# A change to a kernel

A Trainium2 kernel in raw Bass. Each change is traced through the code before it is run; then its result is given, and at the end why.

## The inputs

From the reference program:

~~~python
D_MODEL = 1024
BATCH = 1
SEQ = 1024
DEPTH = 1
D_MIX = 2 * D_MODEL
GLA_HEADS = 4
GLA_DV = D_MIX // 2
GLA_DK = GLA_DV // 2
GLA_HEAD_K = GLA_DK // GLA_HEADS
GLA_HEAD_V = GLA_DV // GLA_HEADS
GLA_GATE_RANK = 16
GLA_GATE_TAU = 16.0
GLA_CHUNK = 64
SSD_DINNER = D_MIX - GLA_DV
SSD_HEADDIM = 64
SSD_HEADS = SSD_DINNER // SSD_HEADDIM
SSD_GROUPS = 2
SSD_HPG = SSD_HEADS // SSD_GROUPS
SSD_STATE = 64
SSD_CONV = 4
SSD_CHUNK = 64
SSD_CONV_DIM = SSD_DINNER + 2 * SSD_GROUPS * SSD_STATE
IN_SIZES = (GLA_DK, GLA_DK, GLA_DV, GLA_DV, GLA_GATE_RANK, SSD_DINNER, SSD_CONV_DIM, SSD_HEADS)
D_IN_PROJ = GLA_DK * 2 + GLA_DV * 2 + GLA_GATE_RANK + SSD_DINNER + SSD_CONV_DIM + SSD_HEADS
MEM_LEN = 256
MEM_HEADS = 4
MEM_HEAD_DIM = D_MODEL // MEM_HEADS
PEER_HEADS = 8
PEER_N_KEYS = 128
PEER_EXPERTS = PEER_N_KEYS * PEER_N_KEYS
PEER_KEY_DIM = 128
PEER_HALF = PEER_KEY_DIM // 2
PEER_TOPK = 16
PEER_BLOCK = 64
DEEPNORM_ALPHA = (2.0 * DEPTH) ** 0.25
LN_EPS = 1e-5
~~~

The reference program's inputs, by name, type and shape:

~~~text
x: float32 [1, 1024, 1024]
mem: float32 [1, 256, 1024]
w_in: float32 [1, 1024, 5408]
gla_wg2: float32 [1, 16, 512]
gla_bg: float32 [1, 512]
gla_norm_g: float32 [1, 256]
ssd_conv_w: float32 [1, 4, 1280]
ssd_conv_b: float32 [1, 1280]
ssd_dt_bias: float32 [1, 16]
ssd_a_log: float32 [1, 16]
ssd_d: float32 [1, 16]
ssd_norm_g: float32 [1, 1024]
w_out: float32 [1, 2048, 1024]
ln1_g: float32 [1, 1024]
ln1_b: float32 [1, 1024]
ca_wq: float32 [1, 1024, 1024]
ca_wk: float32 [1, 1024, 1024]
ca_wv: float32 [1, 1024, 1024]
ca_wo: float32 [1, 1024, 1024]
ln2_g: float32 [1, 1024]
ln2_b: float32 [1, 1024]
peer_wq: float32 [1, 1024, 1024]
peer_keys: float32 [1, 2, 128, 64]
peer_u: float32 [1, 16384, 1024]
peer_v: float32 [1, 16384, 1024]
ln3_g: float32 [1, 1024]
ln3_b: float32 [1, 1024]
~~~

## The kernel

This version passes the check below. Parts that the changes do not touch are left out, as marked.

~~~python
from contextlib import ExitStack
import math
import concourse.bass as bass
from concourse import mybir
F32 = mybir.dt.float32
F32R = mybir.dt.float32r
U32 = mybir.dt.uint32
BF16 = mybir.dt.bfloat16
ALU = mybir.AluOpType
ACT = mybir.ActivationFunctionType
AX = mybir.AxisListType.X
P = 128
SEQ = 1024
D = 1024
TILES = SEQ // P
# ... lines 16 to 19 left out
PHEADS = 8
NKEYS = 128
TOPK = 16
PICKS = PHEADS * TOPK
LAG = TOPK + 4
U_RING = 5
V_RING = 8
QUAD = 32
# ... lines 28 to 74 left out
def allocators(nc, ctx):
    def sb(name, shape, dt):
        return ctx.enter_context(nc.sbuf_tensor(name, shape, dt))
    def psum(name, shape, dt):
        return ctx.enter_context(nc.psum_tensor(name, shape, dt))
# ... lines 80 to 84 left out
def rounded(nc, name, shape):
    with nc.sbuf_tensor(name, shape, F32R) as twin:
# ... lines 87 to 96 left out
def memory_views(shared):
    arena, arena2 = shared["arena"], shared["arena2"]
    split = "p (k n) -> p k n"
    return dict(mem_sb=arena[:, 0:KC * MEM].rearrange(split, k=KC),
# ... lines 101 to 103 left out
                h1=arena[:, 9 * D:10 * D])
def project_inputs(nc, a, scanT_dram, nat_dram, scalars, shared):
    with ExitStack() as ctx:
# ... lines 107 to 163 left out
        with nc.Block() as block:
# ... lines 165 to 220 left out
            def _(pool):
                def split_tr(i, j):
# ... lines 223 to 230 left out
                    pool.tensor_tensor(w_tr_l[j][:, :, :], w_tr[j][:, :, :], w_tr_h[j][:, :, :].bitcast(F32),
                                       ALU.subtract).then_inc(tr_split, 1)
                def split_nat(kind, half):
# ... lines 234 to 241 left out
                    pool.tensor_tensor(w_nat_l[half][:, :, :], w_nat[:, :, :], w_nat_h[half][:, :, :].bitcast(F32),
                                       ALU.subtract).then_inc(nat_split, 1)
# ... lines 244 to 247 left out
                pool.tensor_tensor(w_low_l, w_low[:, :, :], w_low_h.bitcast(F32), ALU.subtract).then_inc(w_low_split, 1)
# ... lines 249 to 253 left out
                for b in range(NTR - 4, NTR):
# ... lines 255 to 258 left out
                    else:
                        last = pool.tensor_tensor(w_nat_l[0][:, ks, :], w_nat[:, ks, :],
                                                  w_nat_h[0][:, ks, :].bitcast(F32), ALU.subtract)
# ... lines 262 to 270 left out
            def _(pe):
                def product(to, stationary, moving, early=False):
                    terms = ((0, 0), (0, 1), (1, 0))
                    for k in range(KC):
                        if early:
                            pe.wait_ge(x_split, 2 * (k + 1))
                        for n, (p, q) in enumerate(terms):
# ... lines 278 to 418 left out
            def _(dve):
# ... lines 420 to 422 left out
                for k in range(KC):
# ... lines 424 to 426 left out
                    dve.tensor_tensor(x_l[:, k, :], x_raw[k], x_h[:, k, :].bitcast(F32),
                                      ALU.subtract).then_inc(x_split, 1)
# ... lines 429 to 432 left out
                def per_head(row):
                    return row.unsqueeze(1).to_broadcast([P, TILES, HEADS_SSD])
                dve.tensor_tensor(dt_tmp[:, 0, :].rearrange(z3, h=HEADS_SSD),
                                  dt_ps[:, 0:TILES * HEADS_SSD].rearrange(z3, h=HEADS_SSD),
                                  per_head(small_rows[:, 0, :]), ALU.add).then_inc(dt_biased, 1)
# ... lines 438 to 443 left out
                dve.scalar_tensor_tensor(dt_tmp[:, 2, :], dt_tmp[:, 0, :], 0.0, dt_tmp[:, 1, :], ALU.max,
                                         ALU.add).then_inc(dve_step, 1)
# ... lines 446 to 449 left out
                dve.scalar_tensor_tensor(a_all[:, :].rearrange(z3, h=HEADS_SSD), dt3, -1.0,
                                         per_head(a_neg[:, :]), ALU.mult, ALU.mult).then_inc(a_ready, 1)
                dve.wait_ge(a_ready, 1)
                dve.tensor_copy(scalars[:, :, 0, :], a_all[:, :].rearrange(z3, h=HEADS_SSD))
                def gate(g):
# ... lines 455 to 458 left out
                    dve.tensor_scalar(t, low_ps[:, :], small_cols[:, g:g + 1], 0.0, ALU.add, ALU.min).then_inc(gate_min, 1)
                    dve.wait_ge(gate_min, g + 1)
                    dve.wait_ge(gate_log, g + 1)
                    dve.tensor_tensor(t, t, conv[g % 2][:, :], ALU.subtract).then_inc(gate_read, 1)
                    dve.wait_ge(gate_read, g + 1)
                    dve.tensor_tensor_scan(t, carry, t, 0.0, ALU.mult, ALU.add).then_inc(gate_sum, 1)
# ... lines 465 to 468 left out
                dve.tensor_scalar(scalars[:, :, 2, :], cs, -1.0, None, ALU.mult)
# ... lines 470 to 472 left out
                dve.tensor_tensor(scalars[:, :, 4, :], scalars[:, :, 5, :], cs, ALU.subtract).then_inc(cs_exp_in, 1)
# ... lines 474 to 476 left out
                dve.tensor_tensor(scalars[:, :, 4, :], scalars[:, :, 4, :], scalars[:, :, 1, :],
                                  ALU.mult)
                dve.wait_ge(staged, NG + NQK)
                for b in range(XBC_BLOCKS):
# ... lines 481 to 484 left out
                    dve.tensor_scalar(conv[j][:, :], padded[j][:, 0:SEQ], taps[:, CONV * b:CONV * b + 1],
                                      small_cols[:, GLA_BLOCKS + CONV * XBC_BLOCKS + b:GLA_BLOCKS + CONV * XBC_BLOCKS + b + 1],
                                      ALU.mult, ALU.add).then_inc(dve_step, 1)
                    for tap in range(1, CONV):
                        dve.wait_ge(dve_step, 3 + 3 * b + tap)
                        last = dve.scalar_tensor_tensor(conv[j][:, :], padded[j][:, tap:tap + SEQ],
                                                        taps[:, CONV * b + tap:CONV * b + tap + 1],
                                                        conv[j][:, :], ALU.mult, ALU.add)
# ... lines 493 to 501 left out
def mix_tokens(nc, a, scanT_dram, nat_dram, scalars, h1_dram, shared):
    with ExitStack() as ctx:
# ... lines 504 to 581 left out
        with nc.Block() as block:
            @block.sync
            def _(sp):
                def load_qkb(t):
                    for w, b0 in enumerate((0, GLA_BLOCKS, 2 * GLA_BLOCKS + XBC_BLOCKS)):
# ... lines 587 to 644 left out
                sp.dma_start(views["h1"], h1_dram[0]).then_inc(shared["h1_loaded"], 16)
# ... lines 646 to 657 left out
            def _(pe):
# ... lines 659 to 678 left out
                def decays(t, s, g):
                    part = f"CS{g}"
                    for c in range(2):
                        pe.matmul(place[part][:, c * 512:(c + 1) * 512], ident16[:, :],
                                  future16[:, :].unsqueeze(1).to_broadcast([P, 4, P]),
                                  start=True, stop=False, skip_group_check=True)
                        for q in range(4):
                            h = 8 * g + 4 * c + q
                            last = pe.matmul(place[part][:, c * 512 + q * P:c * 512 + (q + 1) * P],
                                             scal[:, s, 0, h:h + 1].to_broadcast([P, P]), tri[:, :],
# ... lines 689 to 900 left out
            def _(dve):
# ... lines 902 to 908 left out
                def exponents(t):
                    dve.wait_ge(qkb_loaded, 48 * (t + 1))
                    for lv in range(LEVELS):
                        b, e = pairs(qkb[:, 2, :], lv), pairs(expo[:, lv, :], lv)
                        m = 1 << lv
                        ref = b[:, :, 0, m - 1:m].to_broadcast([P, GLA_BLOCKS * P // (2 * m), m])
                        dve.tensor_tensor(e[:, :, 0, :], ref, b[:, :, 0, :], ALU.subtract)
                        dve.tensor_tensor(e[:, :, 1, :], b[:, :, 1, :], ref, ALU.subtract)
                    b = qkb[:, 2, :].rearrange("p (h u) -> p h u", u=P)
                    dve.tensor_tensor(exp_end[:, :].rearrange("p (h u) -> p h u", u=P),
                                      b[:, :, P - 1:P].to_broadcast([P, GLA_BLOCKS, P]), b,
                                      ALU.subtract).then_inc(expo_in, 1)
                def level_operands(t):
# ... lines 922 to 924 left out
                    for lv in range(LEVELS):
                        e = pairs(expo[:, lv, :], lv)
                        dve.tensor_tensor(pairs(q_lv[:, lv, :], lv)[:, :, 1, :], pairs(qkb[:, 0, :], lv)[:, :, 1, :],
                                          e[:, :, 1, :], ALU.mult)
                        dve.tensor_tensor(pairs(k_lv[:, lv, :], lv)[:, :, 0, :], pairs(qkb[:, 1, :], lv)[:, :, 0, :],
                                          e[:, :, 0, :], ALU.mult)
                    dve.tensor_tensor(q_in[:, :], qkb[:, 0, :], exp_b[:, :], ALU.mult)
                    dve.tensor_tensor(k_end[:, :], qkb[:, 1, :], exp_end[:, :], ALU.mult).then_inc(levels_ready, 1)
                def norm_first(t):
                    dve.wait_ge(made["OUT"], t)
                    dve.wait_ge(x_loaded, 16 * t)
                    dve.scalar_tensor_tensor(x_in[:, :], x_in[:, :], ALPHA, place["OUT"][:, :], ALU.mult,
                                             ALU.add).then_inc(read["OUT"], 1)
# ... lines 938 to 944 left out
                def norm_second(t):
# ... lines 946 to 949 left out
                    dve.tensor_scalar(x_in[:, :], x_in[:, :], moments[:, 0:1], lstd[:, 1:2], ALU.subtract,
                                      ALU.mult).then_inc(norm_step, 1)
                    dve.wait_ge(norm_step, at + 2)
                    dve.tensor_tensor(x_in[:, :], x_in[:, :], ln[:, 0, :], ALU.mult).then_inc(norm_step, 1)
                    dve.wait_ge(norm_step, at + 3)
                    dve.tensor_tensor(x_in[:, :], x_in[:, :], ln[:, 1, :], ALU.add).then_inc(h1_ready, 1)
                def body(t, s):
                    done = [0]
                    def link(ins):
                        done[0] += 1
                        ins.then_inc(dve_step, 1)
                        dve.wait_ge(dve_step, MIX_STEPS * t + done[0])
                    def heads(x, w):
                        return x.rearrange("p (h w) -> p h w", w=w)
                    def each(kind, width, rows=slice(0, P), hs=slice(0, HEADS_SSD)):
                        n = rows.stop - rows.start
                        return scal[rows, s, kind, hs].unsqueeze(2).to_broadcast([n, hs.stop - hs.start, width])
# ... lines 967 to 972 left out
                    dve.tensor_tensor(heads(xdt[:, :], 64), heads(xs[:, :], 64), each(1, 64), ALU.mult)
                    dve.tensor_tensor(heads(xend[:, :], 64), heads(xs[:, :], 64), each(4, 64), ALU.mult)
                    for h in range(GLA_BLOCKS):
                        dve.wait_ge(made[f"L{h}"], t + 1)
                        dve.tensor_tensor(masked[:, :], place[f"L{h}"][:, :],
                                          level_mask[:, :, :].rearrange("p l u -> p (l u)"),
                                          ALU.mult).then_inc(read[f"L{h}"], 1)
                        dve.wait_ge(read[f"L{h}"], t + 1)
                        dve.tensor_reduce(att[:, h, :], masked[:, :].rearrange("p (l u) -> p u l", u=P),
                                          AX, ALU.add).then_inc(att_ready, 1)
                        dve.wait_ge(att_ready, GLA_BLOCKS * t + h + 1)
                    dve.tensor_tensor(heads(skip[:, :], 64), heads(xs[:, :], 64),
                                      d_row[:, :].unsqueeze(2).to_broadcast([P, HEADS_SSD, 64]),
                                      ALU.mult).then_inc(skip_ready, 1)
                    if not final(t):
                        exponents(t + 1)
                    for g in (1, 0):
                        dve.wait_ge(read[f"CS{g}"], t + 1)
                        part = decay[:, 8 * g:8 * g + 8, :]
                        last = dve.tensor_tensor(part, part, place["CB"][:, g * 512:g * 512 + P].unsqueeze(1)
                                                 .to_broadcast([P, 8, P]), ALU.mult)
                    last.then_inc(decay_ready, 1)
                    dve.wait_ge(o_root, t + 1)
                    link(dve.reciprocal(ms[:, 2, 0:4], ms[:, 1, 0:4]))
                    dve.wait_ge(gate_loaded, 32 * (t + 1))
                    for h in range(GLA_BLOCKS):
                        e = slice(h * 256, (h + 1) * 256)
                        last = dve.scalar_tensor_tensor(o_sb[:, e], place["O"][:, e], ms[:, 2, h:h + 1],
                                                        gate_in[:, 0, e], ALU.mult, ALU.mult)
# ... lines 1002 to 1005 left out
                    for h in range(GLA_BLOCKS):
                        e = slice(h * 256, (h + 1) * 256)
                        last = dve.scalar_tensor_tensor(state[:, e], state[:, e], b_last[:, s, h:h + 1],
                                                        place["SN"][:, e], ALU.mult, ALU.add)
# ... lines 1010 to 1015 left out
                    dve.tensor_tensor(heads(y_sb[:, :], 64), heads(place["YO"][:, :], 64), each(3, 64),
                                      ALU.mult).then_inc(read["YO"], 1)
                    dve.wait_ge(read["YO"], t + 1)
                    dve.tensor_tensor(y_sb[:, :], y_sb[:, :], place["YD"][:, :], ALU.add).then_inc(read["YD"], 1)
                    dve.wait_ge(read["YD"], t + 1)
                    dve.tensor_tensor(y_sb[:, :], y_sb[:, :], gate_in[:, 1, :], ALU.mult).then_inc(y_gated, 1)
# ... lines 1022 to 1025 left out
                    for g, rows in enumerate(sides):
                        last = dve.tensor_tensor(heads(hstate[rows, :], 64), heads(hstate[rows, :], 64),
                                                 each(5, 64, rows, slice(8 * g, 8 * g + 8)), ALU.mult)
                    link(last)
                    for g, rows in enumerate(sides):
                        last = dve.tensor_tensor(hstate[rows, :], hstate[rows, :],
                                                 place["HN"][rows, g * 512:(g + 1) * 512], ALU.add)
# ... lines 1033 to 1036 left out
                    link(dve.reciprocal(ms[:, 2, 4:6], ms[:, 1, 4:6]))
                    for g in range(2):
                        e = slice(g * 512, (g + 1) * 512)
                        last = dve.tensor_scalar(y_sb[:, e], y_sb[:, e], ms[:, 2, 4 + g:5 + g], None, ALU.mult)
# ... lines 1041 to 1051 left out
def retrieval_constants(nc, sb, sem):
    return dict(pwq_r=rounded(nc, "pwq_rounded", [P, KC * D]), pwq=sb("pwq", [P, KC, D], F32), keys=sb("keys", [P, NKEYS], F32),
                iota=sb("iota3", [P, NKEYS + TOPK], F32), ln2_r=rounded(nc, "ln2_rounded", [P, 2, D]),
                ln=sb("ln_rows3", [P, 4, D], F32), consts_loaded=sem("consts3_loaded"), pwq_loaded=sem("pwq_loaded"))
def attend_and_retrieve(nc, a, h1_dram, h2_dram, out, shared, kept):
    with ExitStack() as ctx:
# ... lines 1058 to 1064 left out
        u_ring, work, h1, spread_w, vals = carved(shared["arena"], (U_RING * D, 4 * D, D, V_RING * QUAD, 2 * PHEADS * TOPK))
        u_ring = u_ring.rearrange("p (s n) -> p s n", s=U_RING)
        spread_w = spread_w.rearrange("p (s n) -> p s n", s=V_RING)
        vals = vals.rearrange("p (h k) -> p h k", k=TOPK)
        work_r = carved(shared["arena_r"], (U_RING * D, 4 * D))[1]
        v_ring, best = carved(shared["arena2"], (V_RING * D, PHEADS * TOPK))
        v_ring = v_ring.rearrange("p (s n) -> p s n", s=V_RING)
        best = best.rearrange("p (h k) -> p h k", k=TOPK)
        mem_scores_w, mem_values_w = tables[:, 0], tables[:, 1]
        iota16 = iota[:, 0:TOPK]
        row_first = iota[:, NKEYS:NKEYS + TOPK]
# ... lines 1076 to 1082 left out
        pre2 = h1[:, :]
# ... lines 1084 to 1087 left out
        act_u = sb("act_u", [P, 2, TOPK], F32)
        gelu_v = sb("gelu_v", [P, 2, TOPK], F32)
        w_v = sb("w_v", [P, 2, TOPK], F32)
        vidx = sb("vidx", [P, 2 * PHEADS, TOPK], U32)
        bidx = sb("bidx", [P, PHEADS, TOPK], U32)
        vidx_f = vidx[:, :, :].bitcast(F32)
        place_half = (vals[:, PHEADS:2 * PHEADS, :].rearrange("p h k -> p (h k)"), best[:, :, :].rearrange("p h k -> p (h k)"))
        gexp = bidx[:, :, :].bitcast(F32)
        gsum = sb("gsum", [P, PHEADS], F32)
        ginv = sb("ginv", [P, PHEADS], F32)
# ... lines 1098 to 1123 left out
        picksT = h1[:, 0:3 * DT].rearrange("p (w t) -> p w t", w=3)
# ... lines 1125 to 1167 left out
        front_step, pick_step = sem("front_step"), sem("pick_step")
# ... lines 1169 to 1205 left out
        with nc.Block() as block:
            @block.sync
            def _(sp):
                def next_h1(f):
# ... lines 1210 to 1213 left out
                    sp.dma_start(h1[:, :], h1_dram[f]).then_inc(h1_loaded, 16)
# ... lines 1215 to 1282 left out
            def _(pool):
                def gather_u(t, s, n):
                    g = PICKS * t + n
                    if t == 0 and n in (0, FIRST_HEADS * TOPK):
# ... lines 1287 to 1294 left out
                def gather_v(t, s, n):
                    g = PICKS * t + n
                    if t == 0 and n in (0, FIRST_HEADS * TOPK):
# ... lines 1298 to 1315 left out
            def _(pe):
# ... lines 1317 to 1337 left out
                def front(f, s, n):
                    if n == 0:
# ... lines 1340 to 1342 left out
                        to_T(h1).then_inc(h1T_made, 1)
# ... lines 1344 to 1384 left out
                    if 53 <= n < 55:
# ... lines 1386 to 1390 left out
                        for r in range(8 * q, 8 * q + 8):
                            half, h = r // PHEADS, r % PHEADS
# ... lines 1393 to 1397 left out
                def turn_dense():
                    pe.wait_ge(dense_loaded, 16)
                    pe.wait_ge(keyscores_ready, TILES)
                    for e, to in enumerate((small[:, :], wide[:, 0:D])):
# ... lines 1402 to 1406 left out
                    for w, kind in enumerate((idx_v, gates_v, idx)):
# ... lines 1408 to 1437 left out
                def dense_v(i):
# ... lines 1439 to 1442 left out
                    for e in range(DENSE):
                        mine = slice(e * P, (e + 1) * P)
                        w_h, w_l = wT_h[:, i % WEIGHED, mine], wT_l[:, i % HALF_KEYS, mine]
                        for n, (w, v) in enumerate(((w_h, vb_h[:, i % 2, :]), (w_h, vb_l[:, i % STREAM, :]),
# ... lines 1447 to 1514 left out
            def _(act):
                def gelus(t, h):
                    act.wait_ge(dot_done, PICKS * t + TOPK * (h + 1))
                    if PHEADS * t + h >= 2:
                        act.wait_ge(w_ready, PHEADS * t + h - 1)
# ... lines 1520 to 1526 left out
                def spread(t, s, n):
                    h, j = n // TOPK, n % TOPK
                    if j == 0:
                        act.wait_ge(w_ready, PHEADS * t + h + 1)
# ... lines 1531 to 1537 left out
                def front(f, s, n):
# ... lines 1539 to 1570 left out
                    if n == 56:
# ... lines 1572 to 1574 left out
                        for c, half in enumerate((wide[:, 0:D], small[:, :])):
# ... lines 1576 to 1600 left out
                def turned_dense():
                    act.wait_ge(dense_turned, 1)
                    for e, source in enumerate((small[:, :], wide[:, 0:D])):
# ... lines 1604 to 1663 left out
                def body(t, s):
                    for n in range(PICKS):
                        if n % TOPK == 0 and n > 0:
                            gelus(t, n // TOPK - 1)
                        elif n == 0 and t > 0:
                            gelus(t - 1, PHEADS - 1)
# ... lines 1670 to 1675 left out
                        if t == 0 and n == 34:
                            gate_exps(range(FIRST_HEADS, PHEADS), 2)
# ... lines 1678 to 1680 left out
                        for f, c in chunks_at(slot):
                            if c == 33:
                                gate_exps(range(PHEADS), f + 2)
# ... lines 1684 to 1692 left out
                def last(t, s):
                    gelus(t - 1, PHEADS - 1)
# ... lines 1695 to 1699 left out
            def _(dve):
                def dot(t, s, n):
# ... lines 1702 to 1709 left out
                    dve.tensor_tensor_reduce(out=row, in0=row, in1=against, scale=1.0, scalar=0.0,
                                             op0=ALU.mult, op1=ALU.add,
                                             accum_out=act_u[:, (n // TOPK) % 2, n % TOPK:n % TOPK + 1]
                                             ).then_inc(dot_done, 1)
                def weigh(t, s, h):
                    dve.wait_ge(gelu_done, PHEADS * t + h + 1)
                    if h == 0 or (t == 0 and h == FIRST_HEADS):
                        dve.wait_ge(gates_ready, 1 if t + h == 0 else t + 2 if h == 0 else 2)
                    if PHEADS * t + h >= 2:
                        dve.wait_ge(diag_ready, PICKS * t + TOPK * (h - 1))
                    dve.tensor_tensor(w_v[:, h % 2, :], gelu_v[:, h % 2, :], gates_v[:, t % KEPT, h * TOPK:(h + 1) * TOPK],
                                      ALU.mult).then_inc(w_ready, 1)
                def norm_stats(x, which, step, at):
                    for c in range(2):
                        last = dve.bn_stats(stats[:, which, c, :], x[:, c * 512:(c + 1) * 512])
                    last.then_inc(step, 1)
                    dve.wait_ge(step, at)
                    return dve.bn_aggr(moments[:, which, :], stats[:, which, :, :].rearrange("p c s -> p (c s)"))
                def norm_apply(to, x, which, step, at):
                    dve.reciprocal(rstd[:, which:which + 1], std[:, which:which + 1]).then_inc(step, 1)
                    dve.wait_ge(step, at)
                    dve.tensor_scalar(x, x, moments[:, which, 0:1], rstd[:, which:which + 1],
                                      ALU.subtract, ALU.mult).then_inc(step, 1)
                    dve.wait_ge(step, at + 1)
                    dve.tensor_tensor(x, x, ln[:, 2 * which, :], ALU.mult).then_inc(step, 1)
                    dve.wait_ge(step, at + 2)
                    return dve.tensor_tensor(to, x, ln[:, 2 * which + 1, :], ALU.add)
                def norm3_a(turn, y3, total, done, count):
                    at = TAIL_STEPS * (turn - 1)
                    dve.wait_ge(done, count)
                    dve.scalar_tensor_tensor(y3, y3, ALPHA, total, ALU.mult, ALU.add).then_inc(acc_copied, 1)
                    dve.wait_ge(acc_copied, turn)
                    norm_stats(y3, 1, tail_step, at + 1).then_inc(var3_ready, 1)
                def norm3_b(turn, y3):
                    at = TAIL_STEPS * (turn - 1)
                    dve.wait_ge(std3_ready, turn)
                    norm_apply(y3, y3, 1, tail_step, at + 2).then_inc(y3_ready, 1)
                done = {front_step: 0, pick_step: 0}
                def link(ins, step):
                    done[step] += 1
                    ins.then_inc(step, 1)
                    dve.wait_ge(step, done[step])
                def front(f, s, n):
                    if n == 13:
                        dve.wait_ge(att_made, f + 1)
                        link(dve.tensor_reduce(rowmax[:, :], wide[:, 0:D].rearrange("p (h m) -> p h m", m=MEM),
                                               AX, ALU.max), front_step)
                        dve.tensor_scalar(negmax[:, :], rowmax[:, :], -MEM_SCALE, None,
                                          ALU.mult).then_inc(negmax_ready, 1)
                    if n == 16:
                        dve.wait_ge(probs_exp, f + 1)
                        dve.reciprocal(pinv[:, :], psums[:, :]).then_inc(pinv_ready, 1)
                    if n == 31:
                        dve.wait_ge(ca_made, f + 1)
                        link(dve.scalar_tensor_tensor(pre2, h1[:, :], ALPHA, wide[:, 0:D], ALU.mult,
                                                      ALU.add), front_step)
                        norm_stats(pre2, 0, front_step, done[front_step] + 1).then_inc(var2_ready, 1)
                        done[front_step] += 1
                    if n == 34:
                        dve.wait_ge(std2_ready, f + 1)
                        link(dve.reciprocal(rstd[:, 0:1], std[:, 0:1]), front_step)
                        link(dve.tensor_scalar(pre2, pre2, moments[:, 0, 0:1], rstd[:, 0:1], ALU.subtract,
                                               ALU.mult), front_step)
                    if n == 35:
                        link(dve.tensor_tensor(pre2, pre2, ln[:, 0, :], ALU.mult), front_step)
                    if n == 36:
                        dve.tensor_tensor(h2[:, 0, :] if f == 0 else pre2, pre2, ln[:, 1, :],
                                          ALU.add).then_inc(h2_ready, 1)
                def regroup(to, source):
                    for r in range(SIDE):
                        for c in range(SIDE):
                            last = dve.tensor_copy(
                                to[r * QUAD:(r + 1) * QUAD, :].rearrange("p (b c) -> p b c", c=SIDE)[:, :, c],
                                source[c * QUAD:(c + 1) * QUAD, :].rearrange("p (b r) -> p b r", r=SIDE)[:, :, r])
                    return last
                def top_picks(f, c, hs, turn):
                    G, h0, h1 = len(hs), hs[0], hs[-1] + 1
                    picks = slice(h0 * TOPK, h1 * TOPK)
                    where = v_ring[:, V_RING - 1, :] if f == 0 and h0 == 0 else scores
                    size = G * TOPK * TOPK
                    rows = [half * PHEADS + h for half in range(2) for h in hs]
                    quarter = rows[c % 4 * len(rows) // 4:(c % 4 + 1) * len(rows) // 4]
                    side = (c - 21) % 2
# ... lines 1793 to 1798 stand in the diff
                        return where[:, g * CELLS:(g + 1) * CELLS]
                    if 0 <= c < 4:
                        if c == 0:
                            dve.wait_ge(keyscores_ready, f + 1)
                        for q in quarter:
                            last = dve.max(vals[:, q, 0:8], raw(q))
                        if c == 3:
                            link(last, pick_step)
                    if 4 <= c < 8:
                        for q in quarter:
                            last = dve.max_index(vidx[:, q, 0:8], vals[:, q, 0:8], raw(q))
                        if c == 7:
                            link(last, pick_step)
                    if 8 <= c < 12:
                        for q in quarter:
                            last = dve.match_replace(raw(q), vals[:, q, 0:8], raw(q), LEAST)
                        if c == 11:
                            link(last, pick_step)
                    if 12 <= c < 16:
                        for q in quarter:
                            last = dve.max(vals[:, q, 8:16], raw(q))
                        if c == 15:
                            link(last, pick_step)
                    if 16 <= c < 20:
                        for q in quarter:
                            last = dve.max_index(vidx[:, q, 8:16], vals[:, q, 8:16], raw(q))
                        if c == 19:
                            link(last, pick_step)
                    if c == 20:
                        v4 = vals[:, :, :].rearrange("p (c h) k -> p c h k", c=2)
                        cells = where[:, 0:G * CELLS].rearrange("p (h m) -> p h m", m=CELLS)
                        made = 0
                        for first, count, width in BANDS:
                            band = cells[:, :, made:made + count * width].rearrange("p h (i j) -> p h i j", j=width)
                            last = dve.tensor_tensor(
                                band, v4[:, 0, h0:h1, first:first + count].unsqueeze(3).to_broadcast([P, G, count, width]),
                                v4[:, 1, h0:h1, 0:width].unsqueeze(2).to_broadcast([P, G, count, width]), ALU.add)
                            made += count * width
                        link(last, pick_step)
                    if 21 <= c < 23:
                        for g, h in some:
                            last = dve.max(best[:, h, 0:8], cell(g))
                        if c == 22:
                            link(last, pick_step)
                    if 23 <= c < 25:
                        if c == 23 and f > 1:
                            dve.wait_ge(gates_ready, min(f, GATHERED - 1) + 2 - (f < GATHERED))
                        for g, h in some:
                            last = dve.max_index(bidx[:, h, 0:8], best[:, h, 0:8], cell(g))
                        if c == 24:
                            link(last, pick_step)
                    if 25 <= c < 27:
                        for g, h in some:
                            last = dve.match_replace(cell(g), best[:, h, 0:8], cell(g), LEAST)
                        if c == 26:
                            link(last, pick_step)
                    if 27 <= c < 29:
                        for g, h in some:
                            last = dve.max(best[:, h, 8:16], cell(g))
                        if c == 28:
                            link(last, pick_step)
                    if 29 <= c < 31:
                        for g, h in some:
                            last = dve.max_index(bidx[:, h, 8:16], best[:, h, 8:16], cell(g))
                        if c == 30:
                            link(last, pick_step)
                    if c == 31:
                        flat = bidx[:, h0:h1, :].rearrange("p h k -> p (h k)")
                        bits = where[:, 0:4 * G * TOPK].rearrange("p (w n) -> p w n", w=4)
                        bits_u = where[:, 0:4 * G * TOPK].bitcast(U32).rearrange("p (w n) -> p w n", w=4)
                        for w, mask in enumerate((8, 4, 2, 1)):
                            dve.tensor_scalar(bits_u[:, w, :], flat, mask, None, ALU.bitwise_and)
                        dve.tensor_copy(vidx_f.rearrange("p (c h) k -> p c h k", c=2)[:, :, h0:h1, :],
                                        vidx[:, :, :].rearrange("p (c h) k -> p c h k", c=2)[:, :, h0:h1, :])
                        link(dve.tensor_copy(place_half[0][:, picks], flat), pick_step)
# ... lines 1874 to 1906 stand in the diff
                        if f == 0:
                            dve.wait_ge(idx_ready, turn)
                            regroup(idx_v[:, kept_at, picks], idx[:, kept_at, picks]).then_inc(idx_v_ready, 1)
                    if c == 38 and f >= GATHERED:
                        dve.sem_inc(idx_ready, 1)
                    if c == GATES_CHUNK:
                        dve.wait_ge(gate_exp, turn)
                        link(dve.tensor_reduce(gsum[:, h0:h1], gexp[:, h0:h1, :], AX, ALU.add), pick_step)
                        link(dve.reciprocal(ginv[:, h0:h1], gsum[:, h0:h1]), pick_step)
                        gates = gexp if f < GATHERED else (
                            idx[:, kept_at, :].bitcast(F32).rearrange("p (h k) -> p h k", k=TOPK))
                        last = dve.tensor_tensor(gates[:, h0:h1, :], gexp[:, h0:h1, :],
                                                 ginv[:, h0:h1].unsqueeze(2).to_broadcast([P, G, TOPK]), ALU.mult)
                        if f == 0:
                            link(last, pick_step)
                            regroup(gates_v[:, kept_at, picks], gexp.rearrange("p h k -> p (h k)")[:, picks]
                                    ).then_inc(gates_ready, 1)
                        else:
                            last.then_inc(gates_made if f < GATHERED else picks_ready, 1)
                def hots(b, q):
                    turn = b * GROUPS + q
                    if turn == 0:
                        dve.wait_ge(picksT_ready, 1)
                    if turn >= 2:
                        dve.wait_ge(chosen_made, turn - 1)
                    def per_token(w, n):
                        return picksT[:, w, q * TOKENS:(q + 1) * TOKENS].unsqueeze(2).to_broadcast([P, TOKENS, n])
                    def names(first, n):
                        return iota[:, first:first + n].unsqueeze(1).to_broadcast([P, TOKENS, n])
                    dve.tensor_tensor(hot1[:, q % 2, :, :], names(b * HALF_KEYS, HALF_KEYS), per_token(0, HALF_KEYS),
                                      ALU.is_equal).then_inc(hot_step, 1)
                    dve.tensor_tensor(hot2[:, q % 2, :, :], names(0, NKEYS), per_token(1, NKEYS), ALU.is_equal)
                    dve.wait_ge(hot_step, turn + 1)
                    dve.tensor_tensor(hot1[:, q % 2, :, :], hot1[:, q % 2, :, :], per_token(2, HALF_KEYS),
                                      ALU.mult).then_inc(hot_ready, 1)
                def dense_weigh(i):
                    dve.wait_ge(gelu_d_done, i + 1)
                    dve.wait_ge(chosen_ready, GROUPS * (i // HALF_KEYS + 1))
                    at = chosen[:, i % HALF_KEYS, :]
                    dve.tensor_tensor(at, at, gelu_d[:, i % WEIGHED, :], ALU.mult).then_inc(wT_ready, 1)
                    dve.wait_ge(wT_ready, WT_STEPS * i + 1)
                    dve.tensor_copy(wT_h[:, i % WEIGHED, :], at).then_inc(wT_ready, 1)
                    dve.wait_ge(wT_ready, WT_STEPS * i + 2)
                    dve.tensor_tensor(wT_l[:, i % HALF_KEYS, :], at, wT_h[:, i % WEIGHED, :].bitcast(F32),
                                      ALU.subtract).then_inc(wT_ready, 1)
                def dense_low(i):
                    dve.wait_ge(vb_h_ready, i + 1)
                    dve.tensor_tensor(vb_l[:, i % STREAM, :], vb_ring[:, i % STREAM, :], vb_h[:, i % 2, :].bitcast(F32),
                                      ALU.subtract).then_inc(vb_l_ready, 1)
                def dense(tick):
                    b, r = tick // HALF_TICKS, tick % HALF_TICKS
                    if r < GROUP_TICKS:
                        for q in (2 * r, 2 * r + 1):
                            hots(b, q)
                    at, base = r - GROUP_TICKS, b * HALF_KEYS
                    if at in (2, 3):
                        dense_weigh(base + at - 2)
                    elif at >= 4 and at % 2 == 0 and at <= 2 * HALF_KEYS - 2:
                        dense_weigh(base + at // 2)
                    for i in split_at(tick - 1):
                        dense_low(i)
                dve.memset(eps[:, :], LN_EPS).then_inc(consts_loaded, 1)
                for c in range(SIDE):
                    rows = slice(c * QUAD, (c + 1) * QUAD)
                    dve.tensor_copy(comb[rows, :], ident[rows, rows]).then_inc(comb_ready, 1)
                for n in range(FRONT_STAGES):
                    if n == 34:
                        dve.wait_ge(consts_loaded, 49)
                    front(0, 0, n)
                for c in range(CHUNKS):
                    top_picks(0, c, range(FIRST_HEADS), 1)
                def body(t, s):
                    for n in range(PICKS):
                        dot(t, s, n)
                        if t == 0 and 1 <= n <= CHUNKS:
                            top_picks(0, n - 1, range(FIRST_HEADS, PHEADS), 2)
                        if n % TOPK == 2 and n > TOPK:
                            weigh(t, s, n // TOPK - 1)
                        elif n == 2 and t > 0:
                            weigh(t - 1, 1 - s, PHEADS - 1)
# ... lines 1987 to 1993 left out
                        for f, c in chunks_at(slot):
                            top_picks(f, c, range(PHEADS), f + 2)
# ... lines 1996 to 2004 left out
                def last(t, s):
                    weigh(t - 1, 1 - s, PHEADS - 1)
# ... lines 2007 to 2009 left out
def program(nc, a, out):
    scanT = nc.dram_tensor("scanT_dram", (2 * GLA_BLOCKS + XBC_BLOCKS + GLA_BLOCKS, P, SEQ), F32).ap()
    nat = nc.dram_tensor("nat_dram", (3, TILES, P, D), F32).ap()
    h1 = nc.dram_tensor("h1_dram", (TILES, P, D), F32).ap()
    h2 = nc.dram_tensor("h2_dram", (TILES, P, D), F32).ap()
    with ExitStack() as ctx:
        sb, psum, sem = allocators(nc, ctx)
        shared = shared_memory(nc, sb, sem)
        with ExitStack() as inner:
            scalars = inner.enter_context(nc.sbuf_tensor("scalars", [P, TILES, KINDS, HEADS_SSD], F32))
            project_inputs(nc, a, scanT, nat, scalars, shared)
            mix_tokens(nc, a, scanT, nat, scalars, h1, shared)
        attend_and_retrieve(nc, a, h1, h2, out, shared, retrieval_constants(nc, sb, sem))
def kernel(**inputs):
# ... lines 2024 to 2028 left out
    def chunks(w):
        return w.reshape(-1, P, w.shape[-1]).transpose(1, 0, 2)
    def rows(*v):
        return np.broadcast_to(np.stack(v)[None], (P, len(v), v[0].shape[-1]))
# ... lines 2033 to 2049 left out
    given = {
# ... lines 2051 to 2053 left out
        "w_tr": np.stack([chunks(w_tr[:, i:i + P]) for i in range(0, w_tr.shape[1], P)]),
        "w_nat": np.stack([chunks(w_nat[:, i:i + 512]) for i in range(0, w_nat.shape[1], 512)]),
# ... lines 2056 to 2062 left out
        "future16": np.where(u[:, None] > u[None], -1e30, 0.0).astype(ml_dtypes.bfloat16),
# ... lines 2064 to 2076 left out
        "iota": np.broadcast_to(np.concatenate([np.arange(NKEYS), firsts]).astype(np.float32), (P, NKEYS + TOPK)),
# ... lines 2078 to 2080 left out
    for name, v in given.items():
        v = np.ascontiguousarray(v)
        arrays[f"in_{name}_dram"] = v
        args[name] = nc.dram_tensor(f"in_{name}_dram", v.shape, _mybir.dt.from_np(v.dtype), kind="ExternalInput").ap()
# ... lines 2085 to 2088 left out
~~~

## The check

Each version is built for the chip and then run in the instruction-level simulator with its race detector on. The run must end, and the outputs must be finite and agree with the reference within bounds. A version can fail by a data race, a semaphore race, a deadlock, NaN or inf, wrong values, a read of memory that it has not written, or a refusal by the build. The simulator fills memory that was never written with NaN and refuses most reads of bytes that still belong to an earlier tile. The race detector takes semaphore waits and drains, with what follows from them, as order. Queue order serves between TensorE's matmuls and transposes, except in the row-tile case below; on another engine it does not order a compute instruction's write after an earlier compute instruction's read, whatever the distance. It also counts as data races, when nothing orders them, two engines on one PSUM bank and 32-partition quadrant, reads included; two matmuls from different row tiles of one tiling mode into one bank and quadrant; and two Pool instructions in which different Q7 cores both read or both write the same 16 partitions, the cores being counted from each operand's start partition. A wait on an engine's compute instruction covers its earlier compute instructions. Most reads of SBUF or PSUM bytes last written under another tensor's name are refused, padding included.

## Change 1, to the kernel above

~~~diff
--- before.py
+++ after.py
@@ -1793,6 +1793,10 @@
                     kept_at = f % KEPT
                     ihalf = (idx_v[:, kept_at, :].bitcast(F32), gates_v[:, kept_at, :])
                     some = list(enumerate(hs))[side * G // 2:(side + 1) * G // 2]
+                    where16 = where.bitcast(BF16)
+                    GT = G * TOPK
+                    place16, names16, marks16 = ([where16[:, size + (2 * i + half) * GT:size + (2 * i + half + 1) * GT].rearrange(
+                        "p (k h) -> p k h", h=G) for half in range(2)] for i in range(3))
                     def raw(q):
                         return scores[:, q * NKEYS:(q + 1) * NKEYS]
                     def cell(g):
@@ -1874,33 +1878,35 @@
                         dve.tensor_tensor(gexp[:, h0:h1, :], best[:, h0:h1, :],
                                           best[:, h0:h1, 0:1].to_broadcast([P, G, TOPK]),
                                           ALU.subtract).then_inc(gate_logits, 1)
-                        dve.tensor_copy(vals[:, h0:h1, 0:1], vidx_f[:, h0:h1, 0:1])
-                        dve.tensor_tensor(vals[:, h0:h1, 1:TOPK], vidx_f[:, h0:h1, 1:TOPK],
-                                          vidx_f[:, h0:h1, 0:TOPK - 1], ALU.subtract)
+                        dve.tensor_copy(place16[0], bidx[:, h0:h1, :].rearrange("p h k -> p k h"))
+                        first_names = vidx_f[:, h0:h1, :].rearrange("p h k -> p k h")
+                        dve.tensor_copy(names16[0][:, 0:1, :], first_names[:, 0:1, :])
+                        dve.tensor_tensor(names16[0][:, 1:TOPK, :], first_names[:, 1:TOPK, :],
+                                          first_names[:, 0:TOPK - 1, :], ALU.subtract)
+                        dve.tensor_copy(names16[1], vidx_f[:, PHEADS + h0:PHEADS + h1, :].rearrange("p h k -> p k h"))
+                        for half, marks in enumerate((row_first, iota16)):
+                            dve.tensor_copy(marks16[half], marks.unsqueeze(2).to_broadcast([P, TOPK, G]))
                         link(dve.tensor_copy(bits, bits_u), pick_step)
                         for w, (first, _, _) in enumerate(BANDS[1:]):
                             bound = float(sum(rows * width for at, rows, width in BANDS if at < first))
                             last = dve.scalar_tensor_tensor(bits[:, w, :], place_half[0][:, picks], bound, bits[:, w, :],
                                                             ALU.is_lt, ALU.mult)
                         link(last, pick_step)
-                        link(dve.tensor_reduce(place_half[1][:, picks], bits.rearrange("p w n -> p n w"), AX, ALU.add),
-                             pick_step)
+                        link(dve.tensor_reduce(place16[1].rearrange("p k h -> p h k"),
+                                               bits.rearrange("p w (h k) -> p h k w", h=G), AX, ALU.add), pick_step)
                     if 32 <= c < 38:
                         half = (c - 32) // 3
-                        w4 = where[:, 0:size].rearrange("p (h k j) -> p h k j", k=TOPK, j=TOPK)
-                        w3 = where[:, 0:size].rearrange("p (a j) -> p a j", j=TOPK)
-                        wide_shape = [P, G * TOPK, TOPK]
+                        w4 = where16[:, 0:size].rearrange("p (j k h) -> p j k h", j=TOPK, k=TOPK)
+                        shape = [P, TOPK, TOPK, G]
                         if c in (32, 35):
-                            marks = (row_first, iota16)[half]
-                            link(dve.tensor_tensor(w3, place_half[half][:, picks].unsqueeze(2).to_broadcast(wide_shape),
-                                                   marks.unsqueeze(1).to_broadcast(wide_shape),
+                            link(dve.tensor_tensor(w4, place16[half].unsqueeze(1).to_broadcast(shape),
+                                                   marks16[half].unsqueeze(2).to_broadcast(shape),
                                                    (ALU.is_ge, ALU.is_equal)[half]), pick_step)
                         if c in (33, 36):
-                            names = (vals, vidx_f)[half][:, half * PHEADS + h0:half * PHEADS + h1, :]
-                            link(dve.tensor_tensor(w4, w4, names.unsqueeze(2).to_broadcast([P, G, TOPK, TOPK]),
-                                                   ALU.mult), pick_step)
+                            link(dve.tensor_tensor(w4, w4, names16[half].unsqueeze(2).to_broadcast(shape), ALU.mult), pick_step)
                         if c in (34, 37):
-                            link(dve.tensor_reduce(ihalf[half][:, picks], w3, AX, ALU.add), pick_step)
+                            link(dve.tensor_reduce(ihalf[half][:, picks].rearrange("p (h k) -> p k h", h=G),
+                                                   w4.rearrange("p j k h -> p k h j"), AX, ALU.add), pick_step)
                     if c == 38 and f < GATHERED:
                         dve.scalar_tensor_tensor(idx[:, kept_at, picks], ihalf[0][:, picks], float(NKEYS),
                                                  ihalf[1][:, picks], ALU.mult, ALU.add).then_inc(idx_ready, 1)
~~~

### Trace

**Step 1. The diff, hunk by hunk.**
- Hunk 1 (inside `top_picks`, before `raw`): adds `where16 = where.bitcast(BF16)`, `GT = G * TOPK`, and three pairs of bf16 views, `place16`, `names16` and `marks16`, each `[P, TOPK, G]`, laid in `where` from bf16 column `size` on.
- Hunk 2a (`c == 31`): the two writes of `vals[:, h0:h1, ...]` go. In come a copy of `bidx` into `place16[0]`, three writes of `names16`, and two copies of marks. They precede the existing `link(dve.tensor_copy(bits, bits_u), pick_step)`.
- Hunk 2b: the reduce of `bits` now goes to `place16[1]` (bf16) instead of `place_half[1]` (fp32 in `best`).
- Hunk 2c (`32 <= c < 38`): `w4` becomes a bf16 array ordered (j, k, h). Compare, multiply and reduce use the new views, and the reduce still writes `ihalf[half]`.
- No semaphore is added or removed. The number of `link` calls is unchanged.

**Step 2. Does the new layout fit inside `where`?**
With G = 8, `size` = 2048 and GT = 128. `w4` takes bf16 columns 0 to 2047, `place16` 2048 to 2303, `names16` 2304 to 2559 and `marks16` 2560 to 2815. The end is 5632 bytes. The old code used `where[:, 0:size]` in fp32, which is 8192 bytes, so the extent shrinks.

For the first group, `where` is a `v_ring` slot of 1024 fp32 columns. The old need was 1024·G bytes and the new one is 704·G, so it fits wherever the old one did.

`bits` takes 4·G·16 fp32, or bf16 columns 0 to 128G - 1. The new views begin at 256G. There is no overlap, and the `where16[:, size + ...]` offsets close the question.

**Step 3. May the new views overwrite cells still being read?**
The last reads of `cell(g)` are the `max_index` calls of c = 29 and 30. At c = 30 stands `link(last, pick_step)`, which increments and waits, and that wait covers the earlier instructions. Writes into `where` at c = 31 follow it.

**Step 4. Are the values exact in bf16?**
Names are key indices 0 to 127, and their first differences lie within ±127. Places index cells; the cell count is in left-out lines, but bf16 holds integers exactly up to 256, and the bands of a 16 by 16 triangle stay below that. Marks are of the same kind. Compares give 0 or 1 and products stay small integers. The final reduce writes into fp32 `ihalf`. Precision itself gives no fault, given the right inputs.

**Step 5. Shapes of the wide operations.**
`w4` is `[P, 16(j), 16(k), G]`. `place16[half].unsqueeze(1)` repeats over j, and `marks16[half].unsqueeze(2)` repeats over k with j leading. Entry (j, k, h) compares the place of pick k of head h with mark j, the old relation reordered. The reduce view `"p j k h -> p k h j"` sums over j, and its destination `"p (h k) -> p k h"` matches. All lie in SBUF from partition 0, so no quadrant mismatch arises.

**Step 6. The sources of the c = 31 copies, in order.**
The names read `vidx_f`, which was written by `dve.tensor_copy(vidx_f..., vidx...)` before `link(dve.tensor_copy(place_half[0][:, picks], flat), pick_step)`. That link covers the write, so `names16` reads ordered data. The marks come from `iota`, loaded beforehand.

Now `place16[0]`: `dve.tensor_copy(place16[0], bidx[:, h0:h1, :].rearrange("p h k -> p k h"))`. Does `bidx` still hold the picked cell indices at that point? The instruction directly before it in the stream is
`dve.tensor_tensor(gexp[:, h0:h1, :], best[:, h0:h1, :], ..., ALU.subtract).then_inc(gate_logits, 1)`,
and `gexp = bidx[:, :, :].bitcast(F32)`. The two names cover the same bytes for heads h0 to h1. The logits therefore replace the indices one instruction before the indices are read.

The old code kept the indices by copying `flat` to `place_half[0]` first and linking that copy. It never read `bidx` again after the subtract. The new line does.

**Step 7. Is anything between the subtract and the new read an order?**
The subtract increments `gate_logits`. No `dve.wait_ge` follows before the copy, and the next `link` comes after all the new copies. The write of `gexp` and the read of `bidx` are adjacent on DVE with no wait between them. This arises on the first call, f = 0, c = 31, with the first heads.

**Step 8. The other engine on these bytes.**
`gate_logits` releases the exponentials: ACT calls `gate_exps(...)`, and DVE at `GATES_CHUNK` waits for `gate_exp` and then sums `gexp[:, h0:h1, :]`, so the exponentials land in `gexp`. The body of `gate_exps` is left out. On the printed names, ACT writes those same bytes once `gate_logits` has risen. The DVE copy that reads `bidx` comes after that increment, and no printed wait holds ACT until the copy ends. That is a second unordered pair, a read against a write on two engines.

**Step 9. What the value would be if the order happened to hold.**
The copy reads unsigned words. The top pick has logit 0.0, so its place is 0. Any other pick has a negative float, with a word above 2^31, so its place becomes some 3e9. Then `is_ge` against `row_first` is true for every row, and the telescoped names sum to the last name. The row half of the index would be wrong for nearly every pick. Wrong values stand behind the race.

**Step 10. The bf16 reduce.**
`dve.tensor_reduce(place16[1]..., AX, ALU.add)` sums four fp32 terms into a bf16 output. A low-precision check in the builder could object. Whether one covers this form, or whether left-out lines permit it, is not printed, and the Trainium skill does not say. It stays a lesser possibility. The sums are small integers, so the value itself is exact.

**Step 11. Remaining places.**
`place_half[1]` loses its only printed writer here, and its printed reader is gone too, since c = 35 now takes `place16[1]`. The removed `vals[:, h0:h1]` writes lose their reader at c = 33. `link` counts stay balanced: one at the bits copy, one at the bounds, one at the reduce, then one per chunk from 32 to 37.

**Step 12. Weighing.**
The fault met first in execution is the read of `bidx` after the unlinked write of its alias `gexp`. It lies on every schedule, at the first c = 31, and is joined by ACT's exponentials over the same bytes. Wrong indices would follow if no race were reported. A builder refusal of the bf16 sum is possible but unsupported by the printed lines. The forecast is a data race.

Verdict before the run: it fails with a data race (chance of passing: 4 in 100).

### Result

The version was refused by the build.

~~~text
ValueError: Not accumulating in float32! This might be a precision bug. Fix or silence `with nc.allow_low_precision(reason=...):`
  line 2028, in program: attend_and_retrieve(nc, a, h1, h2, out, shared, retrieval_constants(nc, sb, sem))
  line 1699, in attend_and_retrieve: @block.vector
  line 1983, in _: top_picks(0, c, range(FIRST_HEADS), 1)
  line 1895, in top_picks: link(dve.tensor_reduce(place16[1].rearrange("p k h -> p h k"),
~~~

## Trying a fix

Step 10 named this objection: line 1895's `tensor_reduce` adds into bf16 `place16[1]`, reached from line 1983. The sum needs the fp32 `place_half[1]`, then a cast by copy. Steps 6 and 7's fault stands behind it: `place16[0]` must read the indices kept in `place_half[0]`.

~~~diff
--- before.py
+++ after.py
@@ -1879,5 +1879,5 @@
                                           best[:, h0:h1, 0:1].to_broadcast([P, G, TOPK]),
                                           ALU.subtract).then_inc(gate_logits, 1)
-                        dve.tensor_copy(place16[0], bidx[:, h0:h1, :].rearrange("p h k -> p k h"))
+                        dve.tensor_copy(place16[0], place_half[0][:, picks].rearrange("p (h k) -> p k h", h=G))
                         first_names = vidx_f[:, h0:h1, :].rearrange("p h k -> p k h")
                         dve.tensor_copy(names16[0][:, 0:1, :], first_names[:, 0:1, :])
@@ -1893,6 +1893,7 @@
                                                             ALU.is_lt, ALU.mult)
                         link(last, pick_step)
-                        link(dve.tensor_reduce(place16[1].rearrange("p k h -> p h k"),
-                                               bits.rearrange("p w (h k) -> p h k w", h=G), AX, ALU.add), pick_step)
+                        link(dve.tensor_reduce(place_half[1][:, picks], bits.rearrange("p w n -> p n w"), AX, ALU.add),
+                             pick_step)
+                        dve.tensor_copy(place16[1], place_half[1][:, picks].rearrange("p (h k) -> p k h", h=G))
                     if 32 <= c < 38:
                         half = (c - 32) // 3
~~~

The reduce sums in fp32 and is linked before the cast reads it. The cast is covered by the link at c = 32, before c = 35 reads `place16[1]`, so the count of `pick_step` is unchanged. `place_half[0]` was linked before the logits overwrite `bidx`, which nothing reads afterwards. Space does not grow. Left are the `scores` case of `where.bitcast(BF16)` and left-out users of `where`; a pass is likely. Chance of passing: 86 in 100.

The patched version passed the check.

The run confirms that the build accepts the patched version and that it passes the check; it was not run on a chip. The patch cures the refusal by summing in fp32, and gives up the direct write of `place16[1]`: one more copy follows. No run tests the `place16[0]` hunk alone; that it is needed rests on the reading in steps 6, 7 and 9. The forecast's "nothing reads afterwards" holds, in the printed lines, for the indices in `bidx`; its bytes are read again as `gexp` at `GATES_CHUNK`.

## Why change 1 failed

The builder's own rule decides the case: it refuses an add reduction that does not accumulate in float32, here one with a bf16 output, unless `nc.allow_low_precision` covers it. Before the change the output was `place_half[1][:, picks]`, an fp32 view of `best`. The terms are 0 or one of the masks 8, 4, 2 and 1, so the sum is at most 15 and exact in bf16; the rule looks at the output's type and not at the values.

On a chip. The build refuses this version, so no program exists and nothing reaches a chip.

The trace in hindsight. Step 10 met the right line and then left it as "a lesser possibility", and step 12 called a refusal "unsupported by the printed lines". The check's own list of outcomes names a refusal by the build, this is the only reduction whose output the change turns to bf16, and no `allow_low_precision` is printed around it. A refusal also comes before any run, so it outranks a race on every schedule; step 12 ranked by order of execution.

Steps 6 and 7 found a second fault by reading: `bidx` is read after its alias `gexp` is written. No run shows it, because the refused version never ran, and the patched version takes the places from `place_half[0]` instead. Step 8's pair with ACT is likely, as the body of `gate_exps` is left out.

To carry over. When a change moves the output of an add reduction out of float32, as here into a bf16 view, look first for `nc.allow_low_precision` around it: the message asks for a float32 accumulation or for that context, and a refusal precedes any race.
